# A change to a kernel

A Trainium2 kernel in Tile. Each change is traced through the code before it is run; then its result is given, and at the end why.

## The inputs

From the reference program:

~~~python
D_MODEL = 1024
BATCH = 1
SEQ = 1024
DEPTH = 1
D_MIX = D_MODEL
CONV_CH = D_MIX // 2
CONV_GROUPS = 8
N_HEADS = 8
HEAD_DIM = 64
ATT_CH = N_HEADS * HEAD_DIM
CONV_WIDTH = 31
GRID_W = 64
MAX_KH = 8
KW = 16
EPS = 1e-6
PROJ_OUT = 3 * CONV_CH + 4 * ATT_CH
kernel_name = "hybrid_conformer_conv_natten_block"
_first_inputs = setup_inputs
_narrow_inputs = setup_inputs
_drawn_inputs = setup_inputs
def setup_inputs(seed: int = 0) -> dict:
    key = jax.random.key(seed)
    ks = jax.random.split(key, 16)
    f32 = jnp.float32
    nrm = lambda k, s: jax.random.normal(k, s, f32)
    return {
        "x": nrm(ks[0], (BATCH, SEQ, D_MODEL)),
        "ln_g": 1.0 + 0.01 * nrm(ks[1], (DEPTH, D_MODEL)),
        "w_in": nrm(ks[2], (DEPTH, D_MODEL, PROJ_OUT)) * D_MODEL ** -0.5,
        "b_in": 0.01 * nrm(ks[3], (DEPTH, PROJ_OUT)),
        "dw_w": nrm(ks[4], (DEPTH, CONV_WIDTH, CONV_CH)) * CONV_WIDTH ** -0.5,
        "dw_b": 0.01 * nrm(ks[5], (DEPTH, CONV_CH)),
        "cln_g": 1.0 + 0.01 * nrm(ks[6], (DEPTH, CONV_CH)),
        "cln_b": 0.01 * nrm(ks[7], (DEPTH, CONV_CH)),
        "pw_w": nrm(ks[8], (DEPTH, CONV_CH, CONV_CH)) * CONV_CH ** -0.5,
        "pw_b": 0.01 * nrm(ks[9], (DEPTH, CONV_CH)),
        "rpb": 0.02 * nrm(ks[10], (DEPTH, N_HEADS, 2 * MAX_KH - 1, 2 * KW - 1)),
        "gn_conv_g": 1.0 + 0.01 * nrm(ks[11], (DEPTH, CONV_CH)),
        "gn_att_g": 1.0 + 0.01 * nrm(ks[12], (DEPTH, ATT_CH)),
        "w_out": nrm(ks[13], (DEPTH, D_MIX, D_MODEL)) * D_MIX ** -0.5,
        "final_g": 1.0 + 0.01 * nrm(ks[14], (D_MODEL,)),
    }
def setup_inputs(seed=0):
    import zlib
    import numpy as np
    out = dict(_first_inputs(seed))
    spreads = {}
    factors = {'ln_g': 5.827,
     'dw_b': 29.293,
     'cln_g': 62.635,
     'cln_b': 64.0,
     'pw_b': 45.797,
     'rpb': 8.0,
     'gn_conv_g': 62.548,
     'gn_att_g': 64.0,
     'final_g': 33.043,
     'b_in': 6.355}
    for name, (base, spread) in spreads.items():
        noise = np.random.default_rng([zlib.crc32(name.encode()), seed]).standard_normal(out[name].shape)
        drawn = base * np.exp(spread * noise) if base else spread * noise
        out[name] = __import__('jax').numpy.asarray(drawn.astype(out[name].dtype))
    for name, factor in factors.items():
        out[name] = (out[name] * factor).astype(out[name].dtype)
    return out
def setup_inputs(seed=0):
    out = dict(_narrow_inputs(seed))
    wider = {'cln_g': 8.97,
     'cln_b': 9.09,
     'pw_b': 8.93,
     'gn_conv_g': 8.89,
     'gn_att_g': 9.11,
     'final_g': 6.47}
    for name, times in wider.items():
        mean = out[name].mean()
        out[name] = (mean + times * (out[name] - mean)).astype(out[name].dtype)
    return out
def setup_inputs(seed=0):
    import zlib
    import numpy as np
    out = dict(_drawn_inputs(seed))
    spreads = {}
    factors = {}
    for name, (base, spread) in spreads.items():
        noise = np.random.default_rng([zlib.crc32(name.encode()), seed]).standard_normal(out[name].shape)
        drawn = base * np.exp(spread * noise) if base else spread * noise
        out[name] = __import__('jax').numpy.asarray(drawn.astype(out[name].dtype))
    for name, factor in factors.items():
        out[name] = (out[name] * factor).astype(out[name].dtype)
    return out
~~~

## The kernel

This version passes the check below. Lines that stand in the diff are not repeated here, as marked.

~~~python
# ... lines 1 to 3 stand in the diff
from concourse import mybir
from concourse.masks import make_identity
from concourse._compat import with_exitstack
F32 = mybir.dt.float32
F32R = mybir.dt.float32r
AF = mybir.ActivationFunctionType
ALU = mybir.AluOpType
PSUM = bass.MemoryType.PSUM
DRAM = bass.MemoryType.DRAM
P = 128
D = 1024
T = 1024
NK = D // P
NT = T // P
C = 512
NC4 = C // P
GW = 64
ROWS = 16
KW = 16
KH = 8
TAPS = 31
EPS = 1e-6
NEG = -1e30
CH_A, CH_B, CH_ZC, CH_Q, CH_K, CH_V, CH_ZA = 0, 4, 8, 12, 16, 20, 24
V_LN, V_BIN, V_DWB, V_CLG, V_CLB, V_GNC, V_GNA, V_N = 0, 8, 36, 40, 44, 48, 52, 56
BLK = [(0, 3, 0), (1, 4, 1), (3, 4, 1), (5, 3, 2)]
BW = [24, 32, 24]
HF = [(0, 11), (4, 12)]
def mk(t, offset, dims):
    return bass.AP(tensor=t.tensor, offset=t.offset + offset, ap=dims)
@with_exitstack
def block(ctx: ExitStack, tc: tile.TileContext, x, ln_g, w_in, b_in, dw_w, dw_b,
          cln_g, cln_b, pw_w, pw_b, rpb, gn_conv_g, gn_att_g, w_out, final_g, out):
    nc = tc.nc
    pool = lambda name, bufs, **k: ctx.enter_context(tc.tile_pool(name=name, bufs=bufs, **k))
    const = pool("const", 1)
    hnp = pool("hn", 16)
# ... lines 41 to 47 stand in the diff
    ps = pool("ps", 2, space=PSUM)
    dr = pool("dr", 1, space=DRAM)
    def U(name, dt=F32, shape=(P, 1024)):
        return big.tile(list(shape), dt, tag="u", name=name)
    mhalf = const.tile([P, 8], F32, name="mhalf")
    nc.gpsimd.memset(mhalf, -0.5)
    def rsqrt(out, src, eps=EPS):
        if eps:
            nc.gpsimd.tensor_scalar(out=out, in0=src, scalar1=eps, scalar2=None, op0=ALU.add)
            src = out
        nc.gpsimd.tensor_tensor(out=out, in0=src, in1=mhalf[:, :out.shape[1]], op=ALU.pow)
    def sq_tile(name):
        return att.tile([P, 512], F32, tag="sq", bufs=3, name=name)
    x2 = x[0]
    out2 = out[0]
    ident = const.tile([P, P], F32, name="ident")
    make_identity(nc, ident)
# ... lines 65 to 75 stand in the diff
        v = src[0].rearrange("(a b) -> a b", b=P)
        nc.scalar.dma_start(out=vec[r0:r0 + v.shape[0], :], in_=v)
    cols = const.tile([P, V_N], F32, name="cols")
    pv = ps.tile([P, 512], F32, tag="tr", name="pv")
    nc.tensor.transpose(out=pv[:, :V_N], in_=vec, identity=ident[:V_N, :V_N])
    nc.vector.tensor_copy(out=cols, in_=pv[:, :V_N])
    col = lambda r: cols[:, r:r + 1]
    dwr = att.tile([TAPS, C], F32, tag="sq", bufs=3, name="dwr")
    nc.scalar.dma_start(out=dwr, in_=dw_w[0])
    dwc = const.tile([P, NC4, 32], F32, name="dwc")
    pd = ps.tile([P, 512], F32, tag="tr", name="pd")
    for c in range(NC4):
        nc.tensor.transpose(out=pd[:, c * 32:c * 32 + TAPS], in_=dwr[:, c * P:(c + 1) * P],
                            identity=ident[:TAPS, :TAPS])
# ... lines 90 to 98 stand in the diff
            rs = sm.tile([P, 1], F32, tag="rs", name=f"rs{t}")
            nc.scalar.activation(out=junk, in_=xt[t], func=AF.Square, scale=1.0 / 32.0, accum_out=ss)
            rsqrt(rs, ss)
            nc.vector.tensor_scalar(out=xt[t], in0=xt[t], scalar1=rs, scalar2=None, op0=ALU.mult)
        for k in range(NK):
            pt = ps.tile([P, 512], F32, tag=("tr", "s")[k % 2], name=f"px{h}_{k}")
            for j in range(4):
                nc.tensor.transpose(out=pt[:, j * P:(j + 1) * P],
                                    in_=xt[4 * h + j][:, k * P:(k + 1) * P], identity=ident)
            sl = slice(512 * h, 512 * h + 512)
# ... lines 109 to 124 stand in the diff
        def tok(a):
            return a[:, sl] if order is None else a[:, sl].rearrange(
                "p (r b c) -> p b r c", c=order, b=GW // order)
        pj = ps.tile([P, 512], F32, tag="pj", name=name)
        for k in range(NK):
            nc.tensor.matmul(pj, lhsT=whi[:, k, :], rhs=tok(hi[k]), start=(k == 0), stop=False)
# ... lines 131 to 136 stand in the diff
        wa = wload(CH_A + j)
        uj = U(f"glu{j}")
        for h in range(2):
            pb, sl = proj(wb, h, f"pb{j}_{h}")
            sg = att.tile([P, 512], F32, tag="sq", bufs=3, name=f"sg{j}_{h}")
            nc.scalar.activation(out=sg, in_=pb, func=AF.Sigmoid, bias=col(V_BIN + CH_B + j))
            pa, sl = proj(wa, h, f"pa{j}_{h}")
# ... lines 144 to 156 stand in the diff
        A, B = slice(0, 64), slice(64, 128)
        for h in range(2):
            pq, sl = proj(wq, h, f"pq{i}_{h}", 16)
            for a, (s0, s1) in enumerate(((A, B), (B, A))):
# ... lines 161 to 166 stand in the diff
        for h in range(2):
            pk, sl = proj(wk, h, f"pk{i}_{h}")
            for a, s0 in enumerate((A, B)):
                nc.scalar.activation(out=kh[a][s0, sl], in_=pk[s0], func=AF.Identity, bias=bk[s0])
                nc.vector.scalar_tensor_tensor(out=kl[s0, sl], in0=pk[s0], scalar=bk[s0],
# ... lines 172 to 183 stand in the diff
            pt = ps.tile([P, 4, 2, 64], F32, tag="tr", name=f"pvt{i}_{g4}")
            for g in range(4):
                nc.tensor.transpose(out=pt[:, g], in_=vg[:, 4 * g4 + g], identity=ident)
            gs = slice(4 * g4, 4 * g4 + 4)
            for a in range(2):
# ... lines 189 to 196 stand in the diff
    rp8 = dr.tile([8, 15, 31], F32, name="rp8")
    nc.scalar.dma_start(out=rp8.rearrange("h a b -> (h a) b"), in_=rp)
    neg = att.tile([P, 512], F32, tag="sq", bufs=3, name="neg")
    nc.gpsimd.memset(neg, NEG)
    ab = []
    for t in range(3):
        w = BW[t]
        a = dr.tile([8, 16, 15, w], F32, name=f"ab{t}")
        n = 8 * 16 * 15 * w // P
        nc.scalar.dma_start(out=a.rearrange("h c r w -> (h c) (r w)"), in_=neg[:, :n])
        ab.append(a)
    def skew(t, h, c0, n, start, r0):
        w = BW[t]
        dst = mk(ab[t], ((h * 16 + c0) * 15) * w + start, [[15 * w + 1, n], [w, 15], [1, 16]])
        src = mk(rp8, h * 15 * 31 + r0, [[0, n], [31, 15], [1, 16]])
        nc.sync.dma_start(out=dst, in_=src)
    def fixed(t, c, start, r0):
        nc.sync.dma_start(out=ab[t][:, c, :, start:start + 16], in_=rp8[:, :, r0:r0 + 16])
    for h in range(8):
        skew(0, h, 8, 8, 0, 7)
        skew(1, h, 0, 16, 0, 7)
        skew(2, h, 0, 9, 0, 7)
    for c in range(8):
# ... lines 220 to 235 stand in the diff
        for b in bias[t]:
            nc.gpsimd.memset(b, NEG)
    pt_q = [[const.tile([P, 4, ROWS, 8], F32, name=f"prob{h}_{a}") for a in range(2)] for h in range(2)]
    for h in range(2):
# ... lines 240 to 273 stand in the diff
        if sums is None:
            rsqrt(ms, ms)
        else:
            nc.gpsimd.tensor_tensor(out=sums, in0=sums, in1=sums, op=ALU.mult)
# ... lines 278 to 327 stand in the diff
        q, kh, kl, v = qkv_i
        ytok = att.tile([P, 8, 2, 64], F32, tag="ytok", bufs=1, name=f"ytok{i}")
        for a in range(2):
            head = 2 * i + a
            half = slice(64 * a, 64 * a + 64)
            khg, klg = (z.rearrange("p (r g c) -> p g r c", r=ROWS, c=8) for z in (kh[a], kl))
            sums = sm.tile([P, 8], F32, tag="sums", bufs=2, name=f"sums{head}")
# ... lines 335 to 342 stand in the diff
                    sp = ps.tile([P, 512], F32, tag="s", name=f"s{head}_{b}_{hf}")
                    so = sp[:, :nr * w]
                    qsl = slice(512 * hf + P * b, 512 * hf + P * b + P)
                    nc.tensor.matmul(so, lhsT=q[a][:, qsl], rhs=khg[:, gs, r0:r0 + nr, :], start=True, stop=False)
                    nc.tensor.matmul(so, lhsT=q[a][half, qsl], rhs=klg[half, gs, r0:r0 + nr, :],
                                     start=False, stop=True)
                    pr = pq[hf][:, 0:ng, r0:r0 + nr, :].rearrange("p g r c -> p g (r c)")
                    mx = sm.tile([P, 1], F32, tag="mx", name=f"mx{head}_{b}_{hf}")
                    nc.vector.tensor_tensor_reduce(out=pr, in0=so.rearrange("p (g e) -> p g e", g=ng),
                                                   in1=bias[bt][hf].rearrange("p g r c -> p g (r c)"), scale=-0.125,
                                                   scalar=3e38, op0=ALU.add, op1=ALU.min, accum_out=mx)
                    nc.scalar.activation(out=pr, in_=pr, func=AF.Exp, scale=-1.0, bias=mx,
                                         accum_out=sums[:, 2 * b + hf:2 * b + hf + 1])
                po = ps.tile([P, 512], F32, tag="o", bufs=1, name=f"po{head}_{b}")
                for gg in range(0, ng, 2):
                    n = min(2, ng - gg)
                    ptp = ps.tile([P, 512], F32, tag="tr", name=f"ptp{head}_{b}_{gg}")
                    for e in range(n):
                        for hf in range(2):
                            nc.tensor.transpose(out=ptp[:, e * 256 + hf * P:e * 256 + hf * P + P],
                                                in_=pq[hf][:, gg + e].rearrange("p r c -> p (r c)"),
                                                identity=ident)
                    pth = att.tile([P, 512], F32R, tag="pth", bufs=2, name=f"pth{head}_{b}_{gg}")
                    ptl = att.tile([P, 512], F32R, tag="ptl", bufs=2, name=f"ptl{head}_{b}_{gg}")
                    nc.scalar.activation(out=pth[:, :256 * n], in_=ptp[:, :256 * n], func=AF.Copy)
                    nc.vector.tensor_tensor(out=ptl[:, :256 * n], in0=ptp[:, :256 * n],
                                            in1=pth[:, :256 * n].bitcast(F32), op=ALU.subtract)
                    for e in range(n):
                        vv = v[a][:, g0 + gg + e, :, :]
                        es = slice(256 * e, 256 * e + 256)
                        nc.tensor.matmul(po[:, :256], lhsT=vv, rhs=pth[:, es], start=(gg + e == 0), stop=False)
                        nc.tensor.matmul(po[:, :256], lhsT=vv, rhs=ptl[:, es], start=False, stop=(gg + e == ng - 1))
                os_ = att.tile([P, 256], F32, tag="os", bufs=2, name=f"os{head}_{b}")
                nc.scalar.activation(out=os_, in_=po[:, :256], func=AF.Copy)
# ... lines 377 to 386 stand in the diff
            for e in range(4):
                nc.tensor.transpose(out=pt[:, e * P:(e + 1) * P],
                                    in_=ytok[:, 4 * b2 + e].rearrange("p a d -> p (a d)"), identity=ident)
            for b in range(2):
                c0 = 32 * b2 + 16 * b
# ... lines 392 to 440 stand in the diff
        for n in range(2):
# ... lines 442 to 448 stand in the diff
    import numpy as np
    import concourse.bacc as bacc
    from concourse.bass_utils import run_bass_kernel_spmd
    nc = bacc.Bacc("TRN2", target_bir_lowering=False, num_devices=1)
    arrays, args = {}, []
    for name in _INS:
        a = np.ascontiguousarray(inputs[name])
        arrays[f"in_{name}"] = a
        args.append(nc.dram_tensor(f"in_{name}", a.shape, mybir.dt.from_np(a.dtype), kind="ExternalInput").ap())
    o = nc.dram_tensor("out_0", (1, T, D), F32, kind="ExternalOutput").ap()
    with tile.TileContext(nc) as tc:
        block(tc, *args, o)
    r = run_bass_kernel_spmd(nc, [arrays], core_ids=[0])
    return r.results[0]["out_0"]
~~~

## The check

Each version is built for the chip and then run in the instruction-level simulator with its race detector on. The run must end, and the outputs must be finite and agree with the reference within bounds. A version can fail by a data race, a semaphore race, a deadlock, NaN or inf, wrong values, a read of memory that it has not written, or a refusal by the build. The simulator fills memory that was never written with NaN and refuses most reads of bytes that still belong to an earlier tile. Tile gives a tile its slot at its first write; tiles of one tag take their slots in the order in which the code first writes them, while other ready work may be reordered; a deadlock over slots is found when the kernel is built.

## Change 1, to the kernel above

~~~diff
--- before.py
+++ after.py
@@ -1,3 +1,4 @@
+import itertools
 from contextlib import ExitStack
 import concourse.bass as bass
 import concourse.tile as tile
@@ -41,7 +42,7 @@
     wrp = pool("wr", 2)
     whp = pool("wh", 2)
     wlp = pool("wl", 2)
-    yp = pool("y", 2)
+    yp = pool("y", 1)
     big = pool("big", 12)
     att = pool("att", 1)
     sm = pool("small", 4)
@@ -65,11 +66,11 @@
     ii = const.tile([P, 64], F32, name="ii")
     nc.vector.tensor_copy(out=ii[0:64], in_=ident[0:64, 0:64])
     nc.vector.tensor_copy(out=ii[64:128], in_=ident[64:128, 64:128])
-    xt = []
-    for t in range(NT):
-        xx = U(f"x{t}")
-        nc.sync.dma_start(out=xx, in_=x2[t * P:(t + 1) * P, :])
-        xt.append(xx)
+    xt = [U(f"x{t}") for t in range(NT)]
+    def xload(t):
+        nc.sync.dma_start(out=xt[t], in_=x2[t * P:(t + 1) * P, :])
+    for t in range(4):
+        xload(t)
     vec = sq_tile("vec")[:V_N, :P]
     for r0, src in ((V_LN, ln_g), (V_BIN, b_in), (V_DWB, dw_b), (V_CLG, cln_g),
                     (V_CLB, cln_b), (V_GNC, gn_conv_g), (V_GNA, gn_att_g)):
@@ -90,9 +91,42 @@
         nc.vector.tensor_copy(out=dwc[:, c, :TAPS], in_=pd[:, c * 32:c * 32 + TAPS])
     pwb = const.tile([P, C], F32, name="pwb")
     nc.scalar.dma_start(out=pwb, in_=pw_b[0].partition_broadcast(P))
+    order = []
+    for j in range(NC4):
+        order += [CH_B + j, CH_A + j]
+    for j in range(NC4):
+        order += [CH_Q + j, CH_K + j, CH_V + j]
+    order += [CH_ZA, CH_ZA + 1, CH_ZA + 2, CH_ZC, CH_ZC + 1, CH_ZC + 2, CH_ZC + 3, CH_ZA + 3]
+    raws, splits = {}, {}
+    def wsplit(raw, whi, wlo, eng=None):
+        nc.scalar.activation(out=whi, in_=raw, func=AF.Copy)
+        (eng or nc.gpsimd).tensor_tensor(out=wlo, in0=raw, in1=whi.bitcast(F32), op=ALU.subtract)
+    def wraw(n):
+        if n < len(order) and n not in raws:
+            c = order[n]
+            raws[n] = wrp.tile([P, NK, P], F32, tag="wr", name=f"wr{c}")
+            nc.sync.dma_start(out=raws[n], in_=w_in[0][:, c * P:(c + 1) * P].rearrange("(k p) n -> p k n", p=P))
+    def wprep(n):
+        wraw(n)
+        if n < len(order) and n not in splits:
+            c = order[n]
+            whi = whp.tile([P, NK, P], F32R, tag="wh", name=f"wh{c}")
+            wlo = wlp.tile([P, NK, P], F32R, tag="wl", name=f"wl{c}")
+            wsplit(raws[n], whi, wlo)
+            splits[n] = whi, wlo
+    def wload(c):
+        n = order.index(c)
+        wprep(n)
+        wprep(n + 1)
+        wraw(n + 2)
+        return splits[n]
+    wraw(0)
+    wraw(1)
+    for t in range(4, NT):
+        xload(t)
     hi = [hnp.tile([P, T], F32R, tag="hn", name=f"hi{k}") for k in range(NK)]
     lo = [hnp.tile([P, T], F32R, tag="hn", name=f"lo{k}") for k in range(NK)]
-    for h in range(2):
+    def norm(h):
         for t in range(4 * h, 4 * h + 4):
             junk = wlp.tile([P, 1024], F32, tag="wl", name=f"junk{t}")
             ss = sm.tile([P, 1], F32, tag="ss", name=f"ss{t}")
@@ -109,16 +143,9 @@
             nc.scalar.activation(out=hi[k][:, sl], in_=pt, func=AF.Copy, scale=col(V_LN + k))
             nc.vector.scalar_tensor_tensor(out=lo[k][:, sl], in0=pt, scalar=col(V_LN + k),
                                            in1=hi[k][:, sl].bitcast(F32), op0=ALU.mult, op1=ALU.subtract)
-    def wsplit(raw, whi, wlo):
-        nc.scalar.activation(out=whi, in_=raw, func=AF.Copy)
-        nc.gpsimd.tensor_tensor(out=wlo, in0=raw, in1=whi.bitcast(F32), op=ALU.subtract)
-    def wload(c):
-        raw = wrp.tile([P, NK, P], F32, tag="wr", name=f"wr{c}")
-        nc.sync.dma_start(out=raw, in_=w_in[0][:, c * P:(c + 1) * P].rearrange("(k p) n -> p k n", p=P))
-        whi = whp.tile([P, NK, P], F32R, tag="wh", name=f"wh{c}")
-        wlo = wlp.tile([P, NK, P], F32R, tag="wl", name=f"wl{c}")
-        wsplit(raw, whi, wlo)
-        return whi, wlo
+    norm(0)
+    wprep(0)
+    norm(1)
     def proj(w, h, name, order=None):
         whi, wlo = w
         sl = slice(512 * h, 512 * h + 512)
@@ -131,6 +158,19 @@
             nc.tensor.matmul(pj, lhsT=whi[:, k, :], rhs=tok(lo[k]), start=False, stop=False)
             nc.tensor.matmul(pj, lhsT=wlo[:, k, :], rhs=tok(hi[k]), start=False, stop=(k == NK - 1))
         return pj, sl
+    acc = yp.tile([P, NC4, T], F32, name="acc")
+    ya = yp.tile([P, NC4, T], F32, name="ya")
+    def conv(j):
+        nc.vector.tensor_scalar(out=acc[:, j, :], in0=u[j], scalar1=dwc[:, j, 15:16], scalar2=col(V_DWB + j),
+                                op0=ALU.mult, op1=ALU.add)
+        for kk in range(TAPS):
+            if kk == 15:
+                continue
+            s = kk - 15
+            t0, t1 = max(0, -s), min(T, T - s)
+            nc.vector.scalar_tensor_tensor(out=acc[:, j, t0:t1], in0=u[j][:, t0 + s:t1 + s],
+                                           scalar=dwc[:, j, kk:kk + 1], in1=acc[:, j, t0:t1],
+                                           op0=ALU.mult, op1=ALU.add)
     u = []
     for j in range(NC4):
         wb = wload(CH_B + j)
@@ -144,13 +184,9 @@
             nc.vector.scalar_tensor_tensor(out=uj[:, sl], in0=pa, scalar=col(V_BIN + CH_A + j), in1=sg,
                                            op0=ALU.add, op1=ALU.mult)
         u.append(uj)
-    yc = yp.tile([P, NC4, T], F32, tag="y", name="yc")
-    for j in range(NC4):
-        wz = wload(CH_ZC + j)
-        for h in range(2):
-            pz, sl = proj(wz, h, f"pzc{j}_{h}")
-            nc.scalar.activation(out=yc[:, j, sl], in_=pz, func=AF.Silu, bias=col(V_BIN + CH_ZC + j))
-    def qkv(i):
+        with tc.high_priority(offset=-2500):
+            conv(j)
+    def qkv(i, res):
         q = [U(f"q{i}_{a}", F32R) for a in range(2)]
         wq = wload(CH_Q + i)
         bq, bk, bv = col(V_BIN + CH_Q + i), col(V_BIN + CH_K + i), col(V_BIN + CH_V + i)
@@ -161,6 +197,7 @@
                 nc.scalar.activation(out=q[a][s0, sl], in_=pq[s0], func=AF.Identity, bias=bq[s0])
                 nc.vector.scalar_tensor_tensor(out=q[a][s1, sl], in0=pq[s0], scalar=bq[s0],
                                                in1=q[a][s0, sl].bitcast(F32), op0=ALU.add, op1=ALU.subtract)
+            yield
         wk = wload(CH_K + i)
         kh = [U(f"kh{i}_{a}", F32R) for a in range(2)]
         kl = U(f"kl{i}", F32R)
@@ -172,12 +209,15 @@
                                                in1=kh[a][s0, sl].bitcast(F32), op0=ALU.add, op1=ALU.subtract)
             nc.sync.dma_start(out=kh[0][B, sl].bitcast(F32), in_=kh[0][A, sl].bitcast(F32))
             nc.sync.dma_start(out=kh[1][A, sl].bitcast(F32), in_=kh[1][B, sl].bitcast(F32))
+            yield
         wv = wload(CH_V + i)
         vt = U(f"vt{i}", F32, (P, 8, 2, 64))
         for h in range(2):
             pvv, sl = proj(wv, h, f"pv{i}_{h}", 8)
             nc.scalar.activation(out=vt[:, :, h, :], in_=pvv.rearrange("p (g e) -> p g e", g=8),
                                  func=AF.Identity, bias=bv)
+            if h == 0:
+                yield
         v = [U(f"v{i}_{a}", F32R, (P, 8, 2, 64)) for a in range(2)]
         vg = vt.rearrange("p g h e -> p g (h e)")
         for g4 in range(2):
@@ -189,8 +229,13 @@
                 nc.scalar.activation(out=v[a][:, gs, 0, :], in_=pt[:, :, a, :], func=AF.Copy)
                 nc.vector.tensor_tensor(out=v[a][:, gs, 1, :], in0=pt[:, :, a, :],
                                         in1=v[a][:, gs, 0, :].bitcast(F32), op=ALU.subtract)
-        return q, kh, kl, v
-    cur = qkv(0)
+        res.append((q, kh, kl, v))
+        yield
+    def drain(g):
+        for _ in g:
+            pass
+    pair = []
+    drain(qkv(0, pair))
     rp = sq_tile("rp")[:120, :31]
     nc.scalar.dma_start(out=rp, in_=rpb[0].rearrange("h a b -> (h a) b"))
     nc.scalar.activation(out=rp, in_=rp, func=AF.Copy, scale=8.0)
@@ -220,16 +265,22 @@
         fixed(0, c, 0, 15 - c)
     for c in range(9, 16):
         fixed(2, c, 8, 15 - c)
+    abm = []
     for t in range(3):
         g = BW[t] // 8
         a0 = sq_tile(f"abn{t}")[:, :15 * BW[t]]
         nc.sync.dma_start(out=a0, in_=ab[t].rearrange("h c r w -> (h c) (r w)"))
-        a1 = sq_tile(f"abg{t}")[:, :15 * BW[t]]
-        nc.gpsimd.tensor_copy(out=a1.rearrange("p (g r c) -> p g r c", g=g, c=8),
-                              in_=a0.rearrange("p (r g c) -> p g r c", g=g, c=8))
+        a1 = sq_tile(f"abg{t}")[:, :15 * BW[t]].rearrange("p (g r c) -> p g r c", g=g, c=8)
+        nc.gpsimd.tensor_copy(out=a1, in_=a0.rearrange("p (r g c) -> p g r c", g=g, c=8))
         a2 = dr.tile([8, 16, g, 15, 8], F32, name=f"abt{t}")
-        nc.sync.dma_start(out=a2.rearrange("h c g r e -> (h c) (g r e)"), in_=a1)
+        nc.sync.dma_start(out=a2.rearrange("h c g r e -> (h c) (g r e)"), in_=a1.rearrange("p g r c -> p (g r c)"))
+        a3 = sq_tile(f"abm{t}")[:, :16 * BW[t]].rearrange("p (g r c) -> p g r c", g=g, c=8)
+        nc.gpsimd.memset(a3, NEG)
+        nc.gpsimd.tensor_copy(out=a3[:, :, 4:12, :], in_=a1[:, :, 3:11, :])
+        a4 = dr.tile([8, 16, g, 16, 8], F32, name=f"abw{t}")
+        nc.sync.dma_start(out=a4.rearrange("h c g r e -> (h c) (g r e)"), in_=a3.rearrange("p g r c -> p (g r c)"))
         ab[t] = a2
+        abm.append(a4)
     bias = []
     for t in range(3):
         bias.append([const.tile([P, BW[t] // 8, HF[h][1], 8], F32, name=f"bias{t}_{h}") for h in range(2)])
@@ -240,34 +291,20 @@
         for a in range(2):
             nc.gpsimd.memset(pt_q[h][a], 0.0)
     def load_bias(head, t):
-        for hf in range(2):
-            for r in range(8):
-                ra = 8 * hf + r
-                rs = min(max(ra - 4, 0), 8)
-                off = rs - HF[hf][0]
-                rho = rs - ra + 7
-                nc.sync.dma_start(out=bias[t][hf][16 * r:16 * r + 16, :, off:off + 8, :],
-                                  in_=ab[t][head, :, :, rho:rho + 8, :])
-    acc = yp.tile([P, NC4, T], F32, tag="y", name="acc")
-    for j in range(NC4):
-        nc.vector.tensor_scalar(out=acc[:, j, :], in0=u[j], scalar1=dwc[:, j, 15:16], scalar2=col(V_DWB + j),
-                                op0=ALU.mult, op1=ALU.add)
-        for kk in range(TAPS):
-            if kk == 15:
-                continue
-            s = kk - 15
-            t0, t1 = max(0, -s), min(T, T - s)
-            nc.vector.scalar_tensor_tensor(out=acc[:, j, t0:t1], in0=u[j][:, t0 + s:t1 + s],
-                                           scalar=dwc[:, j, kk:kk + 1], in1=acc[:, j, t0:t1],
-                                           op0=ALU.mult, op1=ALU.add)
-    pwh = [U(f"pwh{a}", F32R, (P, 2, C)) for a in range(2)]
-    pwl = [U(f"pwl{a}", F32R, (P, 2, C)) for a in range(2)]
-    for a in range(2):
-        raw = wrp.tile([P, 2, C], F32, tag="wr", name=f"pwr{a}")
-        nc.sync.dma_start(out=raw, in_=pw_w[0][256 * a:256 * a + 256, :].rearrange("(k p) n -> p k n", p=P))
-        wsplit(raw, pwh[a], pwl[a])
-    def group_scale(src, ms, name, sums=None):
-        sq = sq_tile(f"sq_{name}")
+        g = BW[t] // 8
+        for hf, rq, full in ((0, 0, False), (0, 4, True), (1, 0, True), (1, 4, False)):
+            src, nr = (abm[t], 16) if full else (ab[t], 15)
+            k0 = 0 if full or hf == 0 else 4
+            n = HF[hf][1] if full else 8
+            row = (HF[hf][0] + k0) - (8 * hf + rq) + 7 + (1 if full else 0)
+            sap = mk(src, head * 16 * g * nr * 8 + row * 8,
+                     [[-8, 4], [g * nr * 8, 16], [nr * 8, g], [1, n * 8]])
+            nc.sync.dma_start(out=bias[t][hf][16 * rq:16 * rq + 64, :, k0:k0 + n, :], in_=sap)
+    for t in range(3):
+        load_bias(0, t)
+    def group_scale(src, ms, name, sums=None, sq=None):
+        if sq is None:
+            sq = sq_tile(f"sq_{name}")
         nc.scalar.activation(out=sq, in_=src, func=AF.Square, scale=0.125)
         nc.vector.tensor_reduce(out=ms, in_=sq.rearrange("p (g d) -> p g d", d=64),
                                 axis=mybir.AxisListType.X, op=ALU.add)
@@ -278,50 +315,6 @@
             nc.gpsimd.tensor_scalar(out=sums, in0=sums, scalar1=EPS, scalar2=None, op0=ALU.mult)
             nc.gpsimd.tensor_tensor(out=ms, in0=ms, in1=sums, op=ALU.add)
             rsqrt(ms, ms, 0.0)
-    for t in range(NT):
-        tsl = slice(t * P, (t + 1) * P)
-        p1 = ps.tile([P, 512], F32, tag="tr", name=f"ln{t}")
-        for c in range(NC4):
-            nc.tensor.transpose(out=p1[:, c * P:(c + 1) * P], in_=acc[:, c, tsl], identity=ident)
-        st = sm.tile([P, 6], F32, tag="st", name=f"st{t}")
-        mv = sm.tile([P, 2], F32, tag="mv", name=f"mv{t}")
-        nc.vector.bn_stats(out=st, in_=p1)
-        nc.vector.bn_aggr(out=mv, in_=st)
-        rs = sm.tile([P, 1], F32, tag="rs", name=f"lrs{t}")
-        rsqrt(rs, mv[:, 1:2])
-        xn = sq_tile(f"xn{t}")
-        nc.vector.tensor_scalar(out=xn, in0=p1, scalar1=mv[:, 0:1], scalar2=rs, op0=ALU.subtract, op1=ALU.mult)
-        p2 = ps.tile([P, 512], F32, tag="tr", name=f"lnb{t}")
-        for c in range(NC4):
-            nc.tensor.transpose(out=p2[:, c * P:(c + 1) * P], in_=xn[:, c * P:(c + 1) * P], identity=ident)
-        us = sq_tile(f"us{t}")
-        for c in range(NC4):
-            nc.scalar.activation(out=us[:, c * P:(c + 1) * P], in_=p2[:, c * P:(c + 1) * P], func=AF.Silu,
-                                 scale=col(V_CLG + c), bias=col(V_CLB + c))
-        uh = att.tile([P, 512], F32R, tag="pth", bufs=2, name=f"uh{t}")
-        ul = att.tile([P, 512], F32R, tag="ptl", bufs=2, name=f"ul{t}")
-        nc.scalar.activation(out=uh, in_=us, func=AF.Copy)
-        nc.vector.tensor_tensor(out=ul, in0=us, in1=uh.bitcast(F32), op=ALU.subtract)
-        p3 = ps.tile([P, 512], F32, tag="s", name=f"pw{t}")
-        for c in range(NC4):
-            cs = slice(c * P, (c + 1) * P)
-            ph, pl = pwh[c // 2][:, c % 2, :], pwl[c // 2][:, c % 2, :]
-            nc.tensor.matmul(p3, lhsT=uh[:, cs], rhs=ph, start=(c == 0), stop=False)
-            nc.tensor.matmul(p3, lhsT=uh[:, cs], rhs=pl, start=False, stop=False)
-            nc.tensor.matmul(p3, lhsT=ul[:, cs], rhs=ph, start=False, stop=(c == NC4 - 1))
-        y = sq_tile(f"yv{t}")
-        nc.vector.tensor_tensor(out=y, in0=p3, in1=pwb, op=ALU.add)
-        ms = sm.tile([P, 8], F32, tag="ms", name=f"cms{t}")
-        group_scale(y, ms, f"c{t}")
-        y3 = y.rearrange("p (g d) -> p g d", d=64)
-        nc.vector.tensor_tensor(out=y3, in0=y3, in1=ms.unsqueeze(2).broadcast_to([P, 8, 64]), op=ALU.mult)
-        p4 = ps.tile([P, 512], F32, tag="tr", name=f"yt{t}")
-        for c in range(NC4):
-            nc.tensor.transpose(out=p4[:, c * P:(c + 1) * P], in_=y[:, c * P:(c + 1) * P], identity=ident)
-        for c in range(NC4):
-            nc.vector.scalar_tensor_tensor(out=yc[:, c, tsl], in0=p4[:, c * P:(c + 1) * P], scalar=col(V_GNC + c),
-                                           in1=yc[:, c, tsl], op0=ALU.mult, op1=ALU.mult)
-    ya = yp.tile([P, NC4, T], F32, tag="y", name="ya")
     def grid(ap):
         return ap.rearrange("p (r c) -> p r c", c=GW)
     def attention(i, qkv_i):
@@ -335,8 +328,6 @@
             ot = ps.tile([P, 512], F32, tag="ot", bufs=1, name=f"ot{head}")
             for b, (g0, ng, bt) in enumerate(BLK):
                 w = BW[bt]
-                if b != 2:
-                    load_bias(head, bt)
                 gs = slice(g0, g0 + ng)
                 pq = [pt_q[hf][b % 2] for hf in range(2)]
                 for hf, (r0, nr) in enumerate(HF):
@@ -377,10 +368,16 @@
                 for hf in range(2):
                     e = (2 * b + hf) * 64
                     nc.tensor.matmul(ot[:, e:e + 64], lhsT=os_[:, hf * P:hf * P + P], rhs=ii, start=True, stop=True)
+                if b != 1 and head < 7:
+                    load_bias(head + 1, bt)
+                if b < 3:
+                    yield
             ms = sm.tile([P, 8], F32, tag="ms", name=f"ams{head}")
             group_scale(ot, ms, f"a{head}", sums)
             nc.vector.tensor_tensor(out=ytok[:, :, a, :], in0=ot.rearrange("p (g d) -> p g d", d=64),
                                     in1=ms.unsqueeze(2).broadcast_to([P, 8, 64]), op=ALU.mult)
+            if a == 0:
+                yield
         yg = grid(ya[:, i, :])
         for b2 in range(2):
             pt = ps.tile([P, 512], F32, tag="tr", name=f"yat{i}_{b2}")
@@ -392,49 +389,118 @@
                 nc.scalar.activation(out=yg[:, :, c0:c0 + 16],
                                      in_=pt[:, 256 * b:256 * b + 256].rearrange("p (r c) -> p r c", c=16),
                                      func=AF.Copy, scale=col(V_GNA + i))
-    for i in range(4):
-        attention(i, cur)
-        if i < 3:
-            cur = qkv(i + 1)
-    for j in range(NC4):
-        wz = wload(CH_ZA + j)
-        gz = U(f"gz{j}")
+        yield
+    pwh, pwl = [], []
+    def pw_load():
+        for a in range(2):
+            raw = wrp.tile([P, 2, C], F32, tag="wr", name=f"pwr{a}")
+            nc.sync.dma_start(out=raw, in_=pw_w[0][256 * a:256 * a + 256, :].rearrange("(k p) n -> p k n", p=P))
+            pwh.append(U(f"pwh{a}", F32R, (P, 2, C)))
+            pwl.append(U(f"pwl{a}", F32R, (P, 2, C)))
+            wsplit(raw, pwh[a], pwl[a])
+    def pointwise(t):
+        tsl = slice(t * P, (t + 1) * P)
+        p1 = ps.tile([P, 512], F32, tag="tr", name=f"ln{t}")
+        for c in range(NC4):
+            nc.tensor.transpose(out=p1[:, c * P:(c + 1) * P], in_=acc[:, c, tsl], identity=ident)
+        st = sm.tile([P, 6], F32, tag="st", name=f"st{t}")
+        mv = sm.tile([P, 2], F32, tag="mv", name=f"mv{t}")
+        nc.vector.bn_stats(out=st, in_=p1)
+        nc.vector.bn_aggr(out=mv, in_=st)
+        rs = sm.tile([P, 1], F32, tag="rs", name=f"lrs{t}")
+        rsqrt(rs, mv[:, 1:2])
+        xn = sq_tile(f"xn{t}")
+        nc.vector.tensor_scalar(out=xn, in0=p1, scalar1=mv[:, 0:1], scalar2=rs, op0=ALU.subtract, op1=ALU.mult)
+        p2 = ps.tile([P, 512], F32, tag="tr", name=f"lnb{t}")
+        for c in range(NC4):
+            nc.tensor.transpose(out=p2[:, c * P:(c + 1) * P], in_=xn[:, c * P:(c + 1) * P], identity=ident)
+        us = sq_tile(f"us{t}")
+        for c in range(NC4):
+            nc.scalar.activation(out=us[:, c * P:(c + 1) * P], in_=p2[:, c * P:(c + 1) * P], func=AF.Silu,
+                                 scale=col(V_CLG + c), bias=col(V_CLB + c))
+        uh = att.tile([P, 512], F32R, tag="pth", bufs=2, name=f"uh{t}")
+        ul = att.tile([P, 512], F32R, tag="ptl", bufs=2, name=f"ul{t}")
+        nc.scalar.activation(out=uh, in_=us, func=AF.Copy)
+        nc.vector.tensor_tensor(out=ul, in0=us, in1=uh.bitcast(F32), op=ALU.subtract)
+        p3 = ps.tile([P, 512], F32, tag="s", name=f"pw{t}")
+        for c in range(NC4):
+            cs = slice(c * P, (c + 1) * P)
+            ph, pl = pwh[c // 2][:, c % 2, :], pwl[c // 2][:, c % 2, :]
+            nc.tensor.matmul(p3, lhsT=uh[:, cs], rhs=ph, start=(c == 0), stop=False)
+            nc.tensor.matmul(p3, lhsT=uh[:, cs], rhs=pl, start=False, stop=False)
+            nc.tensor.matmul(p3, lhsT=ul[:, cs], rhs=ph, start=False, stop=(c == NC4 - 1))
+        y = sq_tile(f"yv{t}")
+        nc.vector.tensor_tensor(out=y, in0=p3, in1=pwb, op=ALU.add)
+        ms = sm.tile([P, 8], F32, tag="ms", name=f"cms{t}")
+        group_scale(y, ms, f"c{t}", sq=p3)
+        y3 = y.rearrange("p (g d) -> p g d", d=64)
+        nc.vector.tensor_tensor(out=y3, in0=y3, in1=ms.unsqueeze(2).broadcast_to([P, 8, 64]), op=ALU.mult)
+        p4 = ps.tile([P, 512], F32, tag="tr", name=f"yt{t}")
+        for c in range(NC4):
+            nc.tensor.transpose(out=p4[:, c * P:(c + 1) * P], in_=y[:, c * P:(c + 1) * P], identity=ident)
+        for c in range(NC4):
+            nc.scalar.activation(out=acc[:, c, tsl], in_=p4[:, c * P:(c + 1) * P], func=AF.Copy,
+                                 scale=col(V_GNC + c))
+    def gate(c):
+        j, (c0, y) = c % 4, ((CH_ZC, acc) if c < CH_Q else (CH_ZA, ya))
+        wz = wload(c)
+        gz = U(f"gz{c}")
         for h in range(2):
-            pz, sl = proj(wz, h, f"pza{j}_{h}")
-            nc.scalar.activation(out=gz[:, sl], in_=pz, func=AF.Silu, bias=col(V_BIN + CH_ZA + j))
-            nc.vector.tensor_tensor(out=ya[:, j, sl], in0=ya[:, j, sl], in1=gz[:, sl], op=ALU.mult)
+            pz, sl = proj(wz, h, f"pz{c}_{h}")
+            nc.scalar.activation(out=gz[:, sl], in_=pz, func=AF.Silu, bias=col(V_BIN + c))
+            nc.vector.tensor_tensor(out=y[:, j, sl], in0=y[:, j, sl], in1=gz[:, sl], op=ALU.mult)
+            yield
+    for i in range(3):
+        fill = qkv(i + 1, pair)
+        for n, _ in enumerate(attention(i, pair[i])):
+            if n not in (3, 7):
+                next(fill, None)
+        drain(fill)
+    fill = itertools.chain(*[gate(CH_ZA + j) for j in range(3)])
+    for n, _ in enumerate(attention(3, pair[3])):
+        if n == 0:
+            pw_load()
+        if n not in (0, 4):
+            next(fill, None)
+        pointwise(n)
+    drain(fill)
+    for c in order[-5:]:
+        drain(gate(c))
     woh, wol = [], []
     for k in range(NK):
         raw = wrp.tile([P, D], F32, tag="wr", name=f"wor{k}")
         nc.sync.dma_start(out=raw, in_=w_out[0][k * P:(k + 1) * P, :])
-        a = hnp.tile([P, D], F32R, tag="hn", name=f"woh{k}")
-        b = hnp.tile([P, D], F32R, tag="hn", name=f"wol{k}")
-        wsplit(raw, a, b)
+        if k < 4:
+            a, b = U(f"woh{k}", F32R), U(f"wol{k}", F32R)
+        else:
+            a = hnp.tile([P, D], F32R, tag="hn", name=f"woh{k}")
+            b = hnp.tile([P, D], F32R, tag="hn", name=f"wol{k}")
+        wsplit(raw, a, b, nc.vector if k % 2 else None)
         woh.append(a)
         wol.append(b)
     fg = U("fg")
     nc.sync.dma_start(out=fg, in_=final_g.partition_broadcast(P))
-    for t in range(NT):
+    def split_y(t):
         tsl = slice(t * P, (t + 1) * P)
-        xr = U(f"xr{t}")
-        nc.sync.dma_start(out=xr, in_=x2[tsl, :])
-        yh = U(f"yh{t}", F32R, (P, NK, P))
-        yl = U(f"yl{t}", F32R, (P, NK, P))
-        for e, src in ((0, yc), (4, ya)):
+        yh = hnp.tile([P, NK, P], F32R, tag="hn", name=f"yh{t}")
+        yl = hnp.tile([P, NK, P], F32R, tag="hn", name=f"yl{t}")
+        for e, src in ((0, acc), (4, ya)):
             nc.scalar.activation(out=yh[:, e:e + 4, :], in_=src[:, :, tsl], func=AF.Copy)
             nc.vector.tensor_tensor(out=yl[:, e:e + 4, :], in0=src[:, :, tsl],
                                     in1=yh[:, e:e + 4, :].bitcast(F32), op=ALU.subtract)
-        ss = sm.tile([P, 2], F32, tag="st", name=f"oss{t}")
-        for n in range(2):
-            nsl = slice(512 * n, 512 * n + 512)
-            po = ps.tile([P, 512], F32, tag=("pj", "s", "tr")[(2 * t + n) % 3], name=f"out{t}_{n}")
-            for k in range(NK):
-                nc.tensor.matmul(po, lhsT=yh[:, k, :], rhs=woh[k][:, nsl], start=(k == 0), stop=False)
-                nc.tensor.matmul(po, lhsT=yh[:, k, :], rhs=wol[k][:, nsl], start=False, stop=False)
-                nc.tensor.matmul(po, lhsT=yl[:, k, :], rhs=woh[k][:, nsl], start=False, stop=(k == NK - 1))
-            nc.vector.tensor_tensor(out=xr[:, nsl], in0=po, in1=xr[:, nsl], op=ALU.add)
-            junk = sq_tile(f"oj{t}_{n}")
-            nc.scalar.activation(out=junk, in_=xr[:, nsl], func=AF.Square, scale=1.0 / 32.0, accum_out=ss[:, n:n + 1])
+        return yh, yl
+    def out_mm(po, y, k, n):
+        nsl = slice(512 * n, 512 * n + 512)
+        yh, yl = y
+        nc.tensor.matmul(po, lhsT=yh[:, k, :], rhs=woh[k][:, nsl], start=(k == 0), stop=False)
+        nc.tensor.matmul(po, lhsT=yh[:, k, :], rhs=wol[k][:, nsl], start=False, stop=False)
+        nc.tensor.matmul(po, lhsT=yl[:, k, :], rhs=woh[k][:, nsl], start=False, stop=(k == NK - 1))
+    def finish(t, n, po, xr, ss):
+        nsl = slice(512 * n, 512 * n + 512)
+        nc.vector.tensor_tensor(out=xr[:, nsl], in0=po, in1=xr[:, nsl], op=ALU.add)
+        junk = sq_tile(f"oj{t}_{n}")
+        nc.scalar.activation(out=junk, in_=xr[:, nsl], func=AF.Square, scale=1.0 / 32.0, accum_out=ss[:, n:n + 1])
+    def store(t, xr, ss):
         rs = sm.tile([P, 1], F32, tag="rs", name=f"ors{t}")
         nc.gpsimd.tensor_tensor(out=rs, in0=ss[:, 0:1], in1=ss[:, 1:2], op=ALU.add)
         rsqrt(rs, rs)
@@ -442,7 +508,30 @@
             nsl = slice(512 * n, 512 * n + 512)
             nc.vector.scalar_tensor_tensor(out=xr[:, nsl], in0=xr[:, nsl], scalar=rs, in1=fg[:, nsl],
                                            op0=ALU.mult, op1=ALU.mult)
-            nc.sync.dma_start(out=out2[tsl, nsl], in_=xr[:, nsl])
+            nc.sync.dma_start(out=out2[t * P:(t + 1) * P, nsl], in_=xr[:, nsl])
+    tags = itertools.cycle(("pj", "pj", "s", "s", "tr", "tr"))
+    def start(t):
+        xr = U(f"xr{t}")
+        nc.sync.dma_start(out=xr, in_=x2[t * P:(t + 1) * P, :])
+        ss = sm.tile([P, 2], F32, tag="st", name=f"oss{t}")
+        po = [ps.tile([P, 512], F32, tag=next(tags), name=f"out{t}_{n}") for n in range(2)]
+        return split_y(t), xr, ss, po
+    first = [start(t) for t in range(2)]
+    for k in range(NK):
+        for y, _, _, po in first:
+            for n in range(2):
+                out_mm(po[n], y, k, n)
+    for t, (_, xr, ss, po) in enumerate(first):
+        for n in range(2):
+            finish(t, n, po[n], xr, ss)
+        store(t, xr, ss)
+    for t in range(2, NT):
+        y, xr, ss, po = start(t)
+        for n in range(2):
+            for k in range(NK):
+                out_mm(po[n], y, k, n)
+            finish(t, n, po[n], xr, ss)
+        store(t, xr, ss)
 _INS = ["x", "ln_g", "w_in", "b_in", "dw_w", "dw_b", "cln_g", "cln_b", "pw_w", "pw_b",
         "rpb", "gn_conv_g", "gn_att_g", "w_out", "final_g"]
 def kernel(**inputs):
~~~

### Trace

1. Hunks in order.
- `import itertools` is added.
- `yp` goes from 2 bufs to 1, and its tiles become `acc` and `ya`.
- `x` loads are split 4 + 4 around `wraw(0)`, `wraw(1)` (tag "u", "wr").
- Weight prefetch: `order`, `wraw`, `wprep`, `wload` on "wr", "wh", "wl", two slots each.
- `norm(0)`, `wprep(0)`, `norm(1)`; `junk` shares "wl".
- `conv(j)` moves behind each GLU at lowered priority; the early `yc` gate goes.
- `qkv` becomes a generator with `res`.
- Bias tables gain padded copies `abm`; `load_bias` uses four hand-built reads with a -8 step.
- `group_scale` can take `p3` as scratch.
- `attention` becomes a generator; bias is prefetched after use.
- `pointwise`, `pw_load`, `gate` interleave with attention 3.
- Output: `woh` 0..3 in "u", `yh`/`yl` in "hn", the first two tokens' matmuls interleaved over k.

2. Names. `conv` reads `u[j]` after `u.append(uj)`. `proj` has its own parameter `order`, so `wload` still sees the list. `pwh`/`pwl` are filled by `pw_load()` at n == 0, before `pointwise(0)` in the same trip. `pair[i+1]` is appended by `res.append`, and `drain(fill)` runs before the next `attention`. `gate`: c = 8..11 gives j 0..3 with `acc`, c = 24..27 gives j 0..3 with `ya`. All are defined.

3. Space: `yp` was 2 × 16 KiB under tag "y"; now it is `acc` 16 KiB plus `ya` 16 KiB. No change. The widest `a3` is 16 × 32 = 512 columns, exactly an "sq" tile.

4. Does `wlo0` in "wl" block `norm(1)`? It is held until `proj`, which needs `hi` of both halves. Junk 4..7 then pass one after another through the remaining slot, since slots come from a free pool. `wlo0` itself needs only raw 0. No cycle.

5. Two-ahead prefetch in the GLU: `wb = wload(CH_B + j)` prepares 0 and 1; `wa = wload(CH_A + j)` has n = 1 and prepares 2, although whi0 has its readers further down. whi2's first write needs whi0 released, that is the `pb` matmuls for h = 0, 1. Do those need whi2? They use whi0, wlo0, `hi`, `lo`, "pj", and `sg`/`pa` use "sq" and whi1. None is later in tag "wh" or "wl". The blocked ScalarE copy is simply not ready, and the sigmoids are other ready work that may go ahead. raw 3 takes raw 1's slot after split 1. The same shape repeats at n = 3, 5, 7; at n = 7 whi8 (Q0) waits for whi6 alone. From `qkv` on, `wload(K)` prepares V after the Q projections are written. No cycle here, provided ready work passes a blocked write.

6. "u", 12 slots. x0..7 + u0..3 = 12; qkv(0) takes 8 as x tiles go, u still 4: 12. During attention(0): q 2, kh 2, kl 1, v 2 = 7. The u tiles leave when `conv` ends, and conv needs only `u`, `dwc`, `cols`, `acc`. Fill happens at n = 0, 1, 2, 4, 5, 6, six steps against six yields of `qkv`. By n = 2: q1 2, kh1 2, kl1: 12 exactly.

7. At n = 5 vt1 needs a 13th unless something went. Head 0 is complete before n = 3, and `q[a]`, `kh[a]`, `v[a]` of a = 0 have no reader afterward: 3 free. Then 4 (q0_1, kh0_1, kl0, v0_1) + 5 + vt1 = 10, and n = 6 adds v1_0, v1_1: 12. This matters because `pvt1` in "tr" precedes head 1's block 3 `ptp` tiles in code order; had vt1 or v1 needed head 1's release, that would close a loop. The exact 12 avoids it. Attentions 1 and 2 repeat with 7 + 5, then 4 + 8.

8. Attention 3: 7 held, `pw_load` adds 4 = 11, gz one = 12. n = 3 starts the second gate; its gz waits for the first or for head 6's tiles, all earlier. "wr": raw 21 waits unsplit, so pwr0 and pwr1 share the other slot in turn; each is freed by `wsplit`. Six `next` calls fit three gates of two yields; `order[-5:]` is ZC 0..3, ZA 3, the rest. `pointwise(n)` runs for n = 0..7: `attention` yields 3 + 1 + 3 + 1 = 8.

9. `load_bias` values. (0, 0, False): row 7; r = 0..3 read rows 7..4, matching 7 - ra. (0, 4, True): row = 0 - 4 + 7 + 1 = 4, n = 11. For ra = 4 key 0 reads padded row 4 = old row 3, keys 8..10 read rows 12..14 = NEG. For ra = 7 it starts at row 1: keys 0..2 are NEG, key 3 is row 4, key 10 is row 11. (1, 0, True): row 4 - 8 + 8 = 4, n = 12, up to row 15; ra = 11 starts at 1. (1, 4, False): k0 = 4, row 8 - 12 + 7 = 3 down to 0. All bounds hold. Keys outside the two False parts stay NEG from the memset `nc.gpsimd.memset(b, NEG)`.

10. Shapes: the source is (4, 16, g, 8n), the destination (64, g, n, 8); counts agree, 64·g·8n, and row-major order agrees as partition 16r + c. Would a builder demand equal shapes? The printed lines do not show it. The Trainium skill's DMA page warns that a non-leading SBUF dim stepping whole partitions mis-addresses; here the written SBUF side is one leading dim of 64, and the split is on the DRAM side. This remains the least certain access.

11. Bias order: head 0 is loaded up front; after b = 0 table 0, after b = 2 table 1 (both its users done), after b = 3 table 2, for head + 1. The reads precede in code, and Tile orders the overwrite. `abw`/`abt` are DRAM tiles written before `load_bias`.

12. `group_scale(..., sq=p3)`: ScalarE writes fp32 into PSUM, legal per the Trainium skill's PSUM page; `p3` was last read by the `y` add, and VectorE's reduce takes one PSUM input. Tile orders the same-bank accesses.

13. `acc` reuse: the transposes read `acc[:, c, tsl]`, then the normalised result lands in the same slice, then `gate(ZC)` multiplies. The product equals the former one. `ya` j = 0..2 is complete before its gate; j = 3 is gated after attention 3.

14. Output: "u" holds 8 woh/wol + fg + up to 3 xr. "hn" holds 8 weights + 8 for yh/yl. `tags` gives t0 pj, pj and t1 s, s: four open groups in four banks, so no `first_mm` clears another's bits. t2 takes tr, tr, and t3 returns to pj after `finish`.

15. Weighing: no fault was found. The riskiest accesses are the -8-step bias reads, closed by the bounds in step 9 with the shape question open, and the exact 12 of "u", closed by head 0's releases. The forecast is a pass; next likeliest is a build refusal or slot deadlock.

Verdict before the run: it passes the check (chance of passing: 77 in 100).

### Result

The version was refused by the build.

~~~text
ValueError: I-1254: neuron-cc cannot compile the DMA traced at kernel.py:302. Its source access pattern on abt0_1205 is [[-8, 4], [120, 48], [1, 64]] ([step, count] in elements, after Bass reshaped it to match the other side), starting at element 56. Dim 0 has a step of -8, and only a later dim may step backwards through DRAM. Issue one DMA for each step of dim 0, or copy in forward order and reorder afterwards (a matmul with a flipped identity reverses the partitions of finite values).
  line 550, in kernel: r = run_bass_kernel_spmd(nc, [arrays], core_ids=[0])
~~~

## Trying a fix

The message refuses the DMA in `load_bias` because dim 0 of its source on `abt0_1205` steps by -8; only a later dim may step backwards through DRAM. The numbers fit the first call, head 0 and table 0, with part (0, 0, False): row is 7, so the start is 56. With g = 3 and nr = 15 the row group is 120, the 16 columns and 3 groups merge into 48, and n * 8 is 64. The change set this off with `[-8, 4]` in `sap`, which folds four query rows into one read; all four parts share it. The destination partition is 16r + c, so r cannot move inward. A repair needs forward reads: one DMA for each r, starting at row - r. Plain slices of `src` express that. The other `mk` reads, in `skew`, only step forwards or by 0.

~~~diff
--- before.py
+++ after.py
@@ -298,7 +298,8 @@
             n = HF[hf][1] if full else 8
             row = (HF[hf][0] + k0) - (8 * hf + rq) + 7 + (1 if full else 0)
-            sap = mk(src, head * 16 * g * nr * 8 + row * 8,
-                     [[-8, 4], [g * nr * 8, 16], [nr * 8, g], [1, n * 8]])
-            nc.sync.dma_start(out=bias[t][hf][16 * rq:16 * rq + 64, :, k0:k0 + n, :], in_=sap)
+            for r in range(4):
+                p0 = 16 * (rq + r)
+                nc.sync.dma_start(out=bias[t][hf][p0:p0 + 16, :, k0:k0 + n, :],
+                                  in_=src[head, :, :, row - r:row - r + n, :])
     for t in range(3):
         load_bias(0, t)
~~~

Each read now has the sliced form that the passing kernel used, with equal shapes on both sides and no negative step. The first rows run 7..4, 4..1, 4..1 and 3..0; the ends reach 15 of 15 rows and 16 of 16, so all stay inside. No tile is added, but a call issues 16 DMAs where the change had 4. The main risk is a fault the refusal hid. A pass is likelier. Chance of passing: 81 in 100.

The patched version passed the check.

The run confirms that the build accepts the forward reads and that the result agrees with the reference in the simulator; the patched version was not run on a chip. The patch cures the fault for the check. It gives up the folding in `load_bias`, keeping the `abm` tables and the prefetch. "one DMA for each r" is not the only repair: the message also allows "copy in forward order and reorder afterwards".

## Why change 1 failed

The deciding rule comes from the message: dim 0 of a DRAM source may not step backwards, though a later dim may. The leading dim stepped backwards because each later query row of a group needs its bias one row earlier. Before the change, `load_bias` issued one DMA per query row and put the shift into the slice start `rho = rs - ra + 7`, so no dim had a negative step.

On a chip. The build refuses this version, so no program exists and nothing reaches a chip.

The trace in hindsight. Step 10 went wrong. It asked "Would a builder demand equal shapes?", which was not the obstacle: the message says that the source was reshaped to match the other side. The step then cited the rule on SBUF dims that step whole partitions, which this pattern does not break, and never asked whether a negative step may stand in the leading dim of a DRAM source.

Step 9's row indices and bounds are right, but bounds do not show that the build accepts the direction of a step. Step 15 named "the -8-step bias reads" among the riskiest but closed them by those bounds, and left only the shape question open.

The pattern was fully printed in `sap = mk(...)`. The earlier form, eight forward DMAs per half, showed that the backward walk was new to the kernel. The patched version keeps step 9's row starts and ends and passes. It also makes the shapes of the two sides equal, so its pass alone does not separate the two questions of step 10; the message does, since it refuses the step of dim 0.

To carry over. When a change folds several DMAs into one hand-built DRAM source, check the sign of each step as well as the bounds: this build refuses a negative step in dim 0, though a later dim may step backwards.
